# Four-layer transformer with pooled mixer, cross-attention and gated feed-forward blocks

A Trainium2 kernel in Tile, and a series of changes to it. Each change is traced through the code, then its result is given.

The weights stream by DMA as 282 chunks of 2048 columns through `stage`, and `split_next` turns each half into a rounded part on ScalarE and a remainder on VectorE. TensorE forms each weight product from high and low parts in PSUM banks of `pu` (3) and `psd` (5), while the residual `x` stays in SBUF. Normalisation, attention, convolution and gating are written as generators kept in `side`; `tick` resumes those that are due in spawn order, in `fm` after each 128-column weight block, and `pos` counts those blocks. In `ffn_layer` a `gate` generator scales a bank by `r`, applies a causal three-tap convolution, silu and a product, and stores the result in high and low parts for the down projection. `run` works under `manual_schedule()`, and semaphores between engines follow from the tracked reads and writes of each tile.

## The inputs

The reference program's inputs, by name, type and shape:

~~~text
x: float32 [1, 256, 1024]
rel_bias: float32 [32, 16]
attn_norm: float32 [4, 1024]
ffn_norm: float32 [4, 1024]
w_o: float32 [4, 1024, 1024]
da_w_qkv: float32 [2, 1024, 3072]
da_lambda: float32 [2, 4, 64]
da_subln: float32 [2, 128]
sb_w_qkv: float32 [1, 1024, 3072]
sw_w_qkv: float32 [1, 1024, 1536]
sw_sinks: float32 [1, 16]
ffn_w_up: float32 [4, 1024, 5504]
ffn_conv_w: float32 [4, 3, 5504]
ffn_conv_b: float32 [4, 5504]
ffn_w_down: float32 [4, 2752, 1024]
final_norm: float32 [1024]
mem_2: float32 [1, 256, 1024]
ffn1_pre_g_2: float32 [1, 1024]
ffn1_w_gate_2: float32 [1, 1024, 2816]
ffn1_w_up_2: float32 [1, 1024, 2816]
ffn1_w_down_2: float32 [1, 2816, 1024]
ffn1_post_g_2: float32 [1, 1024]
mix_pre_g_2: float32 [1, 1024]
w_in_2: float32 [1, 1024, 2048]
pool_w_2: float32 [1, 4, 128, 128]
pool_scale_2: float32 [1, 512]
w_out_2: float32 [1, 1024, 1024]
mix_post_g_2: float32 [1, 1024]
xa_pre_g_2: float32 [1, 1024]
mem_g_2: float32 [1, 1024]
xa_wq_2: float32 [1, 1024, 1024]
xa_wkv_2: float32 [1, 1024, 2048]
xa_wo_2: float32 [1, 1024, 1024]
xa_post_g_2: float32 [1, 1024]
ffn2_pre_g_2: float32 [1, 1024]
ffn2_w_gate_2: float32 [1, 1024, 2816]
ffn2_w_up_2: float32 [1, 1024, 2816]
ffn2_w_down_2: float32 [1, 2816, 1024]
ffn2_post_g_2: float32 [1, 1024]
~~~

## The kernel

This version passes the check below. Parts that the changes do not touch are left out, as marked.

~~~python
import math
from contextlib import ExitStack, contextmanager
import numpy as np
import concourse.bacc as bacc
import concourse.bass as bass
import concourse.tile as tile
from concourse import bass_utils, mybir
F32 = mybir.dt.float32
F32R = mybir.dt.float32r
AF = mybir.ActivationFunctionType
OP = mybir.AluOpType
AX = mybir.AxisListType
PSUM = bass.MemoryType.PSUM
DRAM = bass.MemoryType.DRAM
P = 128
T = 256
D = 1024
KT = 8
DEPTH = 4
D_FF = 2752
D_FF2 = 2816
NEG = -1e30
EPS = 1e-6
N_UNITS = 564
N_CHUNKS = N_UNITS // 2
PLAN = [
# ... lines 27 to 29 left out
    dict(steps=(13, 8, 6, 4, 11, 8), last=(15, 8, 6, 0, 8, 2), q=(2, 8), k=(1, 8), q_hi="A", k_hi="A", k_lo="AA",
         norm="VVAV"),
    dict(steps=(14, 15, 11, 0, 9, 3, 9, 2, 9, 1, 12), last=(18, 7, 9, 1, 4, 0, 7, 11, 5, 1, 6), q=(2, 4), k=(6, 2),
         q_hi="A", k_hi="V", k_lo="AA"),
]
MIX_PLAN = dict(steps=(7, 13, 9, 7, 19, 1), last=(6, 17, 9, 10, 2, 7), norm="VVVV")
R_WAIT = (0, 4)
AHEAD = (3, 4, 4, 4)
XA_STEPS = (0, 13, 3, 6)
PACE = dict(mix=13, xa=8, ffn2=3)
NORM_AT = (24, 12, 16, 11)
V_AT = (6, 5, 4, 6)
POST_AT = (4, 3)
LAG = (9, 7, 8, 9)
WARM = 12
DIRECT_LAG = 7
GAINS = (
    ["attn_norm%d" % i for i in range(DEPTH)] + ["ffn_norm%d" % i for i in range(DEPTH)]
    + ["final_norm", "ffn1_pre_g_2", "ffn1_post_g_2", "mix_pre_g_2", "mix_post_g_2", "xa_pre_g_2",
       "mem_g_2", "xa_post_g_2", "ffn2_pre_g_2", "ffn2_post_g_2"]
)
GAIN_COL = {n: KT * i for i, n in enumerate(GAINS)}
SUBLN_COL = KT * len(GAINS)
PSCALE_COL = SUBLN_COL + 2
SINK_COL = PSCALE_COL + 4
CONV_COL = SINK_COL + 32
N_UP = 43
N_VEC = CONV_COL + DEPTH * 4 * N_UP
SW_HEADS = []
for _p in range(2):
    for _r in range(4):
        SW_HEADS.append((8 * _p + _r, 8 * _p + 4 + _r))
def up_cols(i):
    if i < 21:
        return [np.arange(128 * i, 128 * i + 128), np.arange(D_FF + 128 * i, D_FF + 128 * i + 128)]
    a = np.arange(128 * 21, D_FF)
    return [np.concatenate([a, D_FF + a])]
def t5_bucket(dist):
    d = np.maximum(dist, 0)
    large = 16 + (np.log(np.maximum(d, 1).astype(np.float32) / 16) / math.log(8.0) * 16).astype(np.int32)
    return np.where(d < 16, d, np.minimum(large, 31))
class Act:
    def __init__(self, hl, stacked=None):
        self.hl, self.h, self.l, self.done, self.stacked = hl, hl[:, 0], hl[:, 1], set(), stacked
class Net:
    def __init__(self, tc, ctx, A):
# ... lines 76 to 80 left out
        pool = lambda n, b, **k: ctx.enter_context(tc.tile_pool(name=n, bufs=b, **k))
# ... lines 82 to 84 left out
        self.wsp = pool("wsp", 5)
        self.tmp = pool("tmp", 2)
        self.pu = pool("pu", 3, space=PSUM)
        self.psd = pool("psd", 5, space=PSUM)
# ... lines 89 to 92 left out
        self.n_split = 0
        self.chunks = {}
        self.wunits = {}
        self.AHEAD = 3
# ... lines 97 to 99 left out
        self.bt_bufs = 3
        self.lag = LAG[0]
        self.v_at = 5
    def dma_to(self, c):
        while self.n_dma <= min(c, N_CHUNKS - 1):
            i = self.n_dma
            t = self.stage.tile([P, 2048], F32, tag="stage", name="stage")
            if i == 0:
                for q in range(4):
                    qs = slice(q * 512, q * 512 + 512)
                    self.nc.sync.dma_start(out=t[:, qs], in_=self.A["w"][i, :, qs])
                    if q == 2:
                        j = 2 * q
                        self.nc.sync.dma_start(out=self.x[:, j:j + 2], in_=self.A["xT"][:, j:j + 2])
            else:
                n = 2 if i == 1 else 1
                for q in range(n):
                    qs = slice(q * 2048 // n, (q + 1) * 2048 // n)
                    self.nc.sync.dma_start(out=t[:, qs], in_=self.A["w"][i, :, qs])
                    if i == 1 and q == 0:
                        self.nc.sync.dma_start(out=self.x[:, 6:8], in_=self.A["xT"][:, 6:8])
            self.chunks[i] = t
            self.n_dma += 1
    def split_to(self, u):
        while self.n_split <= min(u, N_UNITS - 1):
            self.dma_to(self.n_split // 2 + 3)
            gen = self.split_next(1024, self.lag)
            self.spawn(gen, next(gen))
    def split_next(self, step, lag=0):
        nc = self.nc
        i = self.n_split
        src = self.chunks[i // 2][:, (i % 2) * 1024:(i % 2) * 1024 + 1024]
        hi = self.wsp.tile([P, 1024], F32R, tag="whi", name="whi")
        lo = self.wsp.tile([P, 1024], F32R, tag="wlo", name="wlo")
        self.wunits[i] = (hi, lo)
        self.n_split += 1
        for o in range(0, 1024, step):
            s = slice(o, o + step)
            nc.scalar.activation(hi[:, s], src[:, s], AF.Copy)
            if lag:
                yield lag
            nc.vector.tensor_tensor(lo[:, s], src[:, s], hi[:, s].bitcast(F32), OP.subtract)
            yield 0
    def take(self, n=1):
        u, o = divmod(self.pos, 8)
        assert o + n <= 8
        if o <= 4 < o + n or o == 4:
            self.split_to(u + self.AHEAD)
            self.wunits.pop(u - 1, None)
        self.pos += n
        hi, lo = self.wunits[u]
        return hi[:, o * 128:(o + n) * 128], lo[:, o * 128:(o + n) * 128]
    def wblock(self, name, idx, rows, cols):
        self.rec.append((name, idx, rows, cols))
        return self.take(1)
    def mm(self, out, lhsT, rhs, start, stop):
        self.nc.tensor.matmul(out, lhsT, rhs, start=start, stop=stop, skip_group_check=True)
    def fm(self, specs, act, kts, first=True, last=True, rows=None, wide=False):
        ah, al = act.h, act.l
        for kt in kts:
            rw = rows[kt] if rows is not None else np.arange(128 * kt, 128 * kt + 128)
            while kt not in act.done:
                self.tick(act)
            for out, name, idx, cols, clear in specs:
                hi, lo = self.wblock(name, idx, rw, cols)
                start, stop = first and clear and kt == kts[0], last and kt == kts[-1]
                if wide:
                    if kt == act.stacked:
                        self.mm(out[:, 0], hi, ah[:, kt], start, False)
                        self.mm(out[:, 0], lo, al[:, kt], False, stop)
                    else:
                        self.mm(out, hi, act.hl[:, :, kt], start, False)
                        self.mm(out[:, 0], lo, ah[:, kt], False, stop)
                else:
                    self.mm(out, hi, ah[:, kt], start, False)
                    self.mm(out, hi, al[:, kt], False, False)
                    self.mm(out, lo, ah[:, kt], False, stop)
                self.tick()
    def tm(self, outs, name, idx, cols, act):
        ah, al = act.h, act.l
        n = len(cols) // 128
        shared = n == 2
        for kt in range(KT):
# ... lines 183 to 186 left out
            for t in range(2):
                ts = slice(128 * t, 128 * t + 128)
                self.mm(outs[t], ah[:, kt, ts], hi, kt == 0 and not (shared and t), False)
                self.mm(outs[t], al[:, kt, ts], hi, False, False)
                self.mm(outs[t], ah[:, kt, ts], lo, False, kt == KT - 1)
            self.tick()
    def spawn(self, gen, delay=0, act=None):
        self.side.append([self.pos + delay, gen, act])
    def tick(self, force=False):
        for item in list(self.side):
            if item in self.side and (force is True or item[0] <= self.pos or force and item[2] is force):
                try:
                    item[0] = self.pos + next(item[1])
                except StopIteration:
                    self.side.remove(item)
    def drain(self):
        while self.side:
            self.tick(True)
    def ubank(self):
        return self.pu.tile([P, 512], F32, tag="u", name="u")
    def sbank(self):
        return self.psd.tile([P, 512], F32, tag="s", name="s")
    def gain(self, name, j):
        c = GAIN_COL[name] + j
        return self.vec[:, c:c + 1]
    def pin(self):
        self.nc.scalar.preload_act_table_set("natural_log_exp_and_others")
    def zero(self, out):
        rows, n = out.shape[0], out.shape[-1]
        src = self.ones[P - rows:, 0:1].to_broadcast([rows, n])
        self.nc.scalar.activation(out, src, AF.Copy, scale=0.0)
    def exp_ln(self, out, in_, func, **kw):
        self.nc.scalar.activation(out, in_, func, **kw)
    def silu(self, out, in_):
        self.nc.scalar.activation(out, in_, AF.Silu)
    def new_act(self, tag="xt", pool=None):
        pool = pool or self.res
        return Act(pool.tile([P, 2, KT, T], F32R, tag=tag, name=tag))
    def scaled_split(self, act, j, src, gcol):
        nc = self.nc
        h, l = act.h, act.l
        act.done.add(j)
        nc.scalar.activation(h[:, j], src, AF.Copy, scale=gcol)
        nc.vector.scalar_tensor_tensor(l[:, j], src, gcol, h[:, j].bitcast(F32), op0=OP.mult, op1=OP.subtract)
    def sumsq(self, j, src, n=KT, scale=None, key="ss", late=False):
        nc = self.nc
        kw = {} if scale is None else {"scale": scale}
        if j == 0:
            self.acc[key] = self.tmp.tile([P, T], F32, tag="acc" + key, name="acc" + key, bufs=1)
            nc.scalar.activation(self.acc[key], src, AF.Square, **kw)
            return lambda: None
        sq = self.tmp.tile([P, T], F32, tag="sq", name="sq")
# ... lines 239 to 243 left out
        def add():
            nc.vector.tensor_tensor(self.acc[key], self.acc[key], sq, OP.add)
            self.summed[key] = j + 1
        return add
    def ones_sum(self, acc):
        ps = self.sbank()
        self.mm(ps[:, :T], self.ones, acc, True, self.late is None)
        if self.late is not None:
            self.mm(ps[:, :T], self.ones, self.late, False, True)
            self.late = None
        return ps[:, :T]
    def rsqrt_of(self, out, src, scale):
        nc = self.nc
        ln = self.tmp.tile([P, T], F32, tag="ln", name="ln", bufs=1)[:, 0:out.shape[-1]]
        self.exp_ln(ln, src, AF.Ln, scale=scale, bias=self.eps)
        self.exp_ln(out, ln, AF.Exp, scale=-0.5)
    def norm_r(self, key="ss"):
        r = self.tmp.tile([P, T], F32, tag="r", name="r")
        if key == "direct":
            self.rsqrt_of(r, self.total, 1.0 / D)
            return r
        assert self.summed.pop(key) == KT
        self.rsqrt_of(r, self.ones_sum(self.acc[key]), 1.0 / D)
        return r
    def start_norm(self, f=None, tok=False, delay=10, wait=0):
        self.r = self.rq = self.rtok = None
        def gen():
            while self.summed.get("ss") != KT:
                yield 1
            yield wait
            self.r = self.norm_r()
            if f is not None:
                self.rq = self.tmp.tile([P, T], F32, tag="rq", name="rq", bufs=1)
                self.nc.scalar.activation(self.rq, self.r, AF.Copy, scale=f)
            yield 8
            if tok:
                self.rtok = self.tok_r(self.r)
        self.spawn(gen(), delay)
    def start_direct(self):
        self.r = None
        def gen():
            while self.total is None:
                yield 1
            self.r = self.norm_r("direct")
        self.spawn(gen(), 8)
    def tok_r(self, r):
        ps = self.sbank()
        for t in range(2):
            self.nc.tensor.transpose(ps[:, 128 * t:128 * t + 128], r[:, 128 * t:128 * t + 128], self.ident)
        rt = self.tmp.tile([P, 2], F32, tag="rtok", name="rtok")
        self.nc.vector.tensor_copy(rt, ps[:, 0:T].rearrange("p (t c) -> p t c", t=2)[:, :, 0])
        return rt
    def feed(self, act, j, g, split=True):
        nc, src, gcol = self.nc, self.x[:, j], self.gain(g, j)
        nc.scalar.activation(act.h[:, j], src, AF.Copy, scale=gcol)
        add = self.sumsq(j, src)
        def low():
            nc.vector.scalar_tensor_tensor(act.l[:, j], src, gcol, act.h[:, j].bitcast(F32), op0=OP.mult,
                                           op1=OP.subtract)
            act.done.add(j)
            add()
            yield 0
        self.spawn(low(), 1, act)
# ... lines 307 to 310 left out
        def step(cs, i):
            self.fm([(at(c), name, idx, cols[c], c % 2 == 0) for c in cs], act, order[i:i + 1], i == 0, i == KT - 1,
                    rows=rows)
# ... lines 314 to 325 left out
    def residual_evac(self, act, g):
        def evac(c, ps):
            self.nc.vector.tensor_tensor(self.x[:, c], self.x[:, c], ps, OP.add)
            self.feed(act, c, g)
        return evac
    def copy(self, e, out, in_):
        if e == "A":
            self.nc.scalar.activation(out, in_, AF.Copy)
        else:
            self.nc.vector.tensor_copy(out, in_)
    def q_parts(self, pool, ps):
        q = self.scaled(pool, ps, self.rq, "q", 2)
        plan = self.plan
        qs = pool.tile([P, 2, T], F32R, tag="qs", name="qs")
        def gen():
            self.copy(plan["q_hi"], qs, q.unsqueeze(1).to_broadcast([P, 2, T]))
            yield plan["q"][1]
            for j in range(2):
                own, other = slice(64 * j, 64 * j + 64), slice(64 - 64 * j, 128 - 64 * j)
                nc = self.nc
                nc.vector.tensor_tensor(qs[other, j], q[own], qs[own, j].bitcast(F32), OP.subtract)
            self.made[id(qs)] = qs
        self.spawn(gen(), plan["q"][0])
        return qs
    def k_parts(self, pool, ps, tag="", bufs=2):
        k = self.scaled(pool, ps, self.r, "k", 2)
        plan = self.plan
        ks = pool.tile([P, 2, T], F32R, tag="ks" + tag, name="ks" + tag, bufs=bufs)
        kl = self.klow[self.n_klow % len(self.klow)]
        self.n_klow += 1
        def gen():
            self.copy(plan["k_hi"], ks, k.unsqueeze(1).to_broadcast([P, 2, T]))
            yield plan["k"][1]
            for j in range(2):
                own, other = slice(64 * j, 64 * j + 64), slice(64 - 64 * j, 128 - 64 * j)
                self.nc.vector.tensor_tensor(kl[own, j], k[own], ks[own, j].bitcast(F32), OP.subtract)
                self.copy(plan["k_lo"][j], ks[other, j], ks[own, j])
            self.made[id(ks)] = ks
        self.spawn(gen(), plan["k"][0])
        return ks, kl
    def parts_made(self, q, k):
        while id(q) not in self.made or id(k[0]) not in self.made:
            yield 1
    def head_product(self, out, j, q, queries, k, keys, keys_first=False):
        own = slice(64 * j, 64 * j + 64)
        if isinstance(k, tuple):
# ... lines 372 to 379 left out
    def scores(self, pool, qT, kT, khalf, bt, init):
        nc = self.nc
        s = pool.tile([P, 2, 384], F32, tag="s", name="s")
        mx = pool.tile([P, 4], F32, tag="mx", name="mx")
# ... lines 384 to 394 left out
        nm = pool.tile([P, 4], F32, tag="nm", name="nm")
        sm = pool.tile([P, 4], F32, tag="sm", name="sm")
# ... lines 397 to 404 left out
    def transposed(self, pool, a, ps):
        for i, o in ((0, 0), (1, 128), (2, 256)):
            self.nc.tensor.transpose(ps[:, o:o + 128], a[:, o:o + 128], self.ident)
    def load_bias(self, pool, kind, chans):
        bt = pool.tile([P, 2, 256], F32, tag="bt", name="bt", bufs=self.bt_bufs)
        c0, c1 = chans
        if kind == "alibi":
            self.nc.sync.dma_start(out=bt, in_=self.A["alibi"][c0:c0 + 2].rearrange("h p c -> p h c"))
            return bt
        src = self.bt_d[kind]
        src = src[c0:c1 + 1:c1 - c0]
        self.nc.sync.dma_start(out=bt, in_=src.rearrange("h p c -> p h c"))
        return bt
    def da_head(self, pool, oT, h, slot, q, k, vget):
# ... lines 419 to 426 left out
        rs = pool.tile([P, 4], F32, tag="rs", name="rs")
        nc.vector.reciprocal(rs, sm)
        nc.vector.tensor_scalar(rs[:, 2:4], rs[:, 2:4], self.nlam[:, slot:slot + 1], None, op0=OP.mult)
        a = pool.tile([P, 384], F32, tag="a", name="a")
# ... lines 431 to 439 left out
        aT = pool.tile([P, 384], F32, tag="aT", name="aT")
# ... lines 441 to 449 left out
        sq = pool.tile([P, T], F32, tag="osq", name="osq")
# ... lines 451 to 455 left out
        ro = pool.tile([P, T], F32, tag="ro", name="ro")
        self.rsqrt_of(ro, ss, 1.0 / 128)
        yield steps[7]
        f = pool.tile([P, T], F32, tag="of", name="of")
# ... lines 460 to 465 left out
    def sb_block(self, pool, oT, b, q, k, vget):
        nc = self.nc
        steps = self.plan["last" if b == 7 else "steps"][1:]
        zm = pool.tile([P, 2, 384], F32, tag="s", name="zm")
        e = pool.tile([P, 2, 384], F32, tag="e", name="e")
        sp = pool.tile([P, 2, 384], F32, tag="sp", name="sp")
        sh = pool.tile([P, 2, 384], F32R, tag="sh", name="sh")
        sl = pool.tile([P, 2, 384], F32R, tag="sl", name="sl")
# ... lines 474 to 489 left out
        aT = pool.tile([P, 2, 384], F32, tag="aT2", name="aT2")
# ... lines 491 to 515 left out
    def sm_block(self, pool, oT, b, q, k, vget, sinks, nxt, last):
# ... lines 517 to 527 left out
        if sinks is not None:
            es = pool.tile([P, 4], F32, tag="es", name="es")
# ... lines 530 to 534 left out
        rs = pool.tile([P, 4], F32, tag="rs", name="rs")
# ... lines 536 to 545 left out
        aT = pool.tile([P, 2, 384], F32, tag="aT2", name="aT2")
# ... lines 547 to 556 left out
    def scaled(self, pool, ps, r, tag, bufs=4):
        t = pool.tile([P, T], F32, tag=tag, name=tag, bufs=bufs)
        self.scaled_ins = self.nc.vector.tensor_tensor(t, ps, r, OP.mult).ins
        return t
    def v_unit(self, vs, i, pool, name, idx, c0, xt, bufs=2):
# ... lines 562 to 564 left out
        v = pool.tile([P, 2, 256], F32, tag="v", name="v", bufs=bufs)
        for t in range(2):
            self.nc.scalar.activation(v[:, t], outs[t], AF.Copy, scale=self.rtok[:, t:t + 1])
        def ready():
            vs[i] = v
            yield 0
        self.spawn(ready(), self.v_at)
    def wide_unit(self, bank, name, idx, cols, act, kts=tuple(range(KT)), rows=None):
        out = bank.rearrange("p (a t) -> p a t", a=2)
        self.fm([(out, name, idx, cols, True)], act, kts, rows=rows, wide=True)
        return out
    def unit(self, name, idx, cols, act, kts=tuple(range(KT)), rows=None):
        u = self.ubank()
        self.fm([(u[:, :T], name, idx, cols, True)], act, kts, rows=rows)
        return u[:, :T]
    def units(self, name, idx, cols, act, kts=tuple(range(KT)), rows=None):
        us = [self.ubank()[:, :T] for _ in cols]
        self.fm([(u, name, idx, c, True) for u, c in zip(us, cols)], act, kts, rows=rows)
        return us
    def attn_layer(self, layer, xt):
        nc = self.nc
        mixer, slot = layer % 3, layer // 3
        self.plan = PLAN[layer]
        self.v_at = V_AT[layer]
        self.lag = LAG[layer]
        self.AHEAD = AHEAD[layer]
        with ExitStack() as st:
            pool = st.enter_context(self.tc.tile_pool(name="attn%d" % layer, bufs=2))
            oT = self.new_act("o", st.enter_context(self.tc.tile_pool(name="attno%d" % layer, bufs=1)))
            name = ("da_w_qkv", "sb_w_qkv", "sw_w_qkv")[mixer]
            blk = lambda c: np.arange(c, c + 128)
            self.start_norm(0.125, True, NORM_AT[layer])
            if layer == 0:
                self.spawn(self.small_constants(), 30)
            vs = {}
            rows = None
            if mixer == 2:
                self.bts = {b: self.load_bias(pool, 1, SW_HEADS[b]) for b in range(2)}
                vget = lambda b: vs.get(0) and (vs[0], 128 * (b // 4))
                def nxt(b):
                    if b + 2 < 8:
                        self.bts[b + 2] = self.load_bias(pool, 1, SW_HEADS[b + 2])
                def block(b, ps):
                    q = self.q_parts(pool, ps)
                    sk = self.vec[:, SINK_COL + 4 * b:SINK_COL + 4 * b + 4]
                    plan = self.plan["last" if b == 7 else "steps"]
                    self.spawn(self.sm_block(pool, oT, b, q, kk[b // 4], vget, sk, nxt, b == 7), plan[0], oT)
                rows = [np.concatenate([np.arange(64 * h, 64 * h + 64) for h in SW_HEADS[b]]) for b in range(8)]
                k0, k1, q0 = self.units(name, slot, [blk(D), blk(D + 128), rows[0]], xt)
                kk = [self.k_parts(pool, k, str(i), 1) for i, k in enumerate((k0, k1))]
                block(0, q0)
                self.v_unit(vs, 0, pool, name, slot, D + 256, xt)
                for b in range(1, 8):
                    block(b, self.unit(name, slot, rows[b], xt))
            else:
                vget = lambda h: vs.get(h // 2) and (vs[h // 2], 128 * (h % 2))
                if layer == 0:
                    self.bts = {}
                    self.spawn(self.bias_tables(pool), 2)
                    banks = [self.ubank(), self.ubank()]
                    self.tm(banks, name, slot, np.arange(2 * D, 2 * D + 512), xt)
                    def first_v():
                        v = pool.tile([P, 2, 512], F32, tag="v0", name="v0", bufs=1)
                        for t in range(2):
                            nc.scalar.activation(v[:, t], banks[t], AF.Copy, scale=self.rtok[:, t:t + 1])
                        vs.update({i: v[:, :, 256 * i:256 * i + 256] for i in range(2)})
                        yield 0
                    self.spawn(first_v(), 11)
                elif mixer == 0:
                    self.bts = {h: self.load_bias(pool, 0, (2 * h, 2 * h + 1)) for h in range(2)}
                for h in range(8):
                    cols = [blk(128 * h), blk(D + 128 * h)]
                    if h == 0 and layer == 0:
                        b = self.ubank()
                        q, k = b[:, :T], b[:, T:]
                        self.fm([(q, name, slot, cols[0], True), (k, name, slot, cols[1], False)], xt, range(KT))
                        q, k = self.q_parts(pool, q), self.k_parts(pool, k)
                    elif h == 0:
                        q, k = self.units(name, slot, cols, xt)
                        q, k = self.q_parts(pool, q), self.k_parts(pool, k)
# ... lines 645 to 647 left out
                    head = self.da_head(pool, oT, h, slot, q, k, vget) if mixer == 0 else self.sb_block(
                        pool, oT, h, q, k, vget)
                    self.spawn(head, self.plan["last" if h == 7 else "steps"][0], oT)
                    if h // 2 not in vs and h in (0, 2, 4, 7):
                        self.v_unit(vs, h // 2, pool, name, slot, 2 * D + 128 * (h // 2 * 2), xt, 3)
            xf = self.new_act()
            self.out_proj("w_o", layer, oT, rows, self.residual_evac(xf, "ffn_norm%d" % layer))
        return xf
    def ffn_layer(self, layer, xf, nxt):
        nc = self.nc
        name = "ffn_w_up"
        cv = lambda i, part, tap: self.vec[:, CONV_COL + ((layer * 4 + tap) * N_UP + 2 * i + part):][:, 0:1]
        with ExitStack() as st:
            pool = st.enter_context(self.tc.tile_pool(name="ffn%d" % layer, bufs=2))
            gp = st.enter_context(self.tc.tile_pool(name="ffng%d" % layer, bufs=1))
            ga = Act(gp.tile([P, 2, 22, T], F32R, tag="ghl", name="ghl"), 21)
            gh, gl = ga.h, ga.l
            gz = gl[:, 21]
            self.zero(gz[64:])
            ub = [gp.tile([P, 2, 258], F32, tag="ub%d" % i, name="ub%d" % i) for i in range(3)]
            for t in ub:
                nc.gpsimd.memset(t[:, :, 0:2], 0.0)
            self.lag = 6
            self.AHEAD = 4
            self.start_norm(delay=27)
            order = [0, 21] + list(range(1, 21))
            lead = [up_cols(0), up_cols(21)]
            banks = [self.ubank(), self.ubank()]
            def gate(n, i, bank):
                np_ = len(up_cols(i))
                m = P if np_ == 2 else 64
                while self.r is None:
                    yield 1
                u = ub[n % 3]
                nc.vector.tensor_tensor(
                    u[:, 0:np_, 2:258], bank[:, 0:np_ * T].rearrange("p (a t) -> p a t", t=T),
                    self.r.unsqueeze(1).to_broadcast([P, np_, T]), OP.mult)
                yield 2
                y = pool.tile([P, 2, T], F32, tag="y", name="y")
                for p in range(np_):
                    nc.scalar.activation(y[:, p], u[:, p, 2:258], AF.Identity, scale=cv(i, p, 2), bias=cv(i, p, 3))
                def taps(p):
                    for tap in (1, 0):
                        nc.vector.scalar_tensor_tensor(y[:, p], u[:, p, tap:tap + T], cv(i, p, tap), y[:, p],
                                                       op0=OP.mult, op1=OP.add)
                yield 2
                taps(0)
                yield 1
                gs = pool.tile([P, T], F32, tag="gs", name="gs")
                self.silu(gs[:m], y[:m, 0])
                if np_ == 2:
                    taps(1)
                yield 4
                g = pool.tile([P, T], F32, tag="g", name="g")
                if np_ == 2:
                    nc.vector.tensor_tensor(g, gs, y[:, 1], OP.mult)
                else:
                    nc.scalar.activation(g[:64], y[64:128, 0], AF.Copy)
                    nc.vector.tensor_tensor(g[:64], gs[:64], g[:64], OP.mult)
                nc.scalar.activation(gh[:m, i], g[:m], AF.Copy)
                if np_ == 1:
                    nc.scalar.activation(gz[:64], g[:64], AF.Copy)
                if n == 21:
                    self.pin()
                yield 4
                low = gl[:, i] if np_ == 2 else gh[64:, i]
                nc.vector.tensor_tensor(low, g[:m], gh[:m, i].bitcast(F32), OP.subtract)
                ga.done.add(i)
            def start(n, i, bank, delay=0):
                gen = gate(n, i, bank)
                self.spawn(gen, delay or next(gen), ga)
            self.fm([(b[:, p * T:p * T + T], name, layer, cols, p == 0)
                     for b, parts in zip(banks, lead) for p, cols in enumerate(parts)], xf, range(KT))
            for n, i in enumerate(order):
                if n >= 2:
                    bank = self.ubank()
                    for p, cols in enumerate(up_cols(i)):
                        self.fm([(bank[:, p * T:p * T + T], name, layer, cols, True)], xf, range(KT))
                    start(n, i, bank)
                else:
                    start(n, i, banks[n], 8 * n)
            xn = self.new_act()
            rows = [np.arange(128 * kt, 128 * kt + 128) for kt in range(21)]
            rows.append(np.tile(np.arange(128 * 21, D_FF), 2))
            def after(c, ps):
                for n in range(2):
                    nc.vector.tensor_tensor(self.x[:, c], self.x[:, c], ps[:, n], OP.add)
                nxt(xn, c)
            self.down("ffn_w_down", layer, ga, order, after, rows)
            self.lag = 4
        return xn
    def down(self, name, idx, act, order, after, rows=None):
        cols = [np.arange(128 * c, 128 * c + 128) for c in range(KT)]
        outs = [self.ubank().rearrange("p (a t) -> p a t", a=2) for _ in range(2)]
        self.fm([(out, name, idx, c, True) for out, c in zip(outs, cols)], act, order, rows=rows, wide=True)
        for c in range(2):
            after(c, outs[c])
        for c in range(2, KT):
            after(c, self.wide_unit(self.ubank(), name, idx, cols[c], act, order, rows))
    def swiglu(self, tag, xt, rget, down):
        nc = self.nc
        with ExitStack() as st:
            pool = st.enter_context(self.tc.tile_pool(name=tag, bufs=2))
            gp = st.enter_context(self.tc.tile_pool(name=tag + "g", bufs=1))
            ga = Act(gp.tile([P, 2, 22, T], F32R, tag="ghl", name="ghl"))
            gh, gl = ga.h, ga.l
            self.lag = 6
            rget()
            names = ["%s_%s_2" % (tag, w) for w in ("w_gate", "w_up")]
            blk = lambda i: np.arange(128 * i, 128 * i + 128)
            pair = lambda: [b.rearrange("p (a t) -> p a t", a=2) for b in (self.ubank(), self.sbank())]
            def gate(i, outs):
                u = pool.tile([P, 2, T], F32, tag="u", name="u")
                for p in range(2):
                    nc.scalar.activation(u[:, p], outs[p][:, 1], AF.Copy)
                yield 1
                for p in range(2):
                    nc.vector.tensor_tensor(u[:, p], outs[p][:, 0], u[:, p], OP.add)
                while self.r is None:
                    yield 1
                nc.vector.tensor_tensor(u, u, self.r.unsqueeze(1).to_broadcast([P, 2, T]), OP.mult)
                yield 3
                gs = pool.tile([P, T], F32, tag="gs", name="gs")
                self.silu(gs, u[:, 0])
                yield 3
                g = pool.tile([P, T], F32, tag="g", name="g")
                nc.vector.tensor_tensor(g, gs, u[:, 1], OP.mult)
                nc.scalar.activation(gh[:, i], g, AF.Copy)
                if i == 21:
                    self.pin()
                yield 3
                nc.vector.tensor_tensor(gl[:, i], g, gh[:, i].bitcast(F32), OP.subtract)
                ga.done.add(i)
            lead = [pair(), pair()]
            self.fm([(lead[i][p], names[p], 0, blk(i), True) for i in range(2) for p in range(2)], xt, range(KT),
                    wide=True)
            for i in range(22):
                if i < 2:
                    self.spawn(gate(i, lead[i]), 7 * i, ga)
                else:
                    outs = pair()
                    for p in range(2):
                        self.fm([(outs[p], names[p], 0, blk(i), True)], xt, range(KT), wide=True)
                    gen = gate(i, outs)
                    self.spawn(gen, next(gen), ga)
            down(ga)
            self.lag = 4
    def wide_evac(self, evac):
        def after(c, ps):
            t = self.tmp.tile([P, T], F32, tag="ln", name="ln", bufs=1)
            self.nc.scalar.activation(t, ps[:, 1], AF.Copy)
            self.nc.vector.tensor_tensor(t, ps[:, 0], t, OP.add)
            evac(c, t)
        return after
    def post_evac(self, gcol, late=False):
        def after(c, ps):
            add = self.sumsq(c, ps, key="post", late=late)
            self.nc.scalar.activation(self.f[:, c], ps, AF.Copy, scale=gcol(c))
            add()
        return after
    def post_apply(self, act, g, pace, direct=False):
        nc = self.nc
        if direct:
            total = self.sbank()[:, 0:T]
            warm = self.sbank()
        r = self.norm_r("post")
# ... lines 814 to 817 left out
        def apply(c):
            nc.vector.tensor_tensor(self.f[:, c], self.f[:, c], r, OP.mult)
            nc.vector.tensor_tensor(self.x[:, c], self.x[:, c], self.f[:, c], OP.add)
# ... lines 821 to 829 left out
    def direct_feed(self, act, c, g, total):
        nc = self.nc
        self.scaled_split(act, c, self.x[:, c], self.gain(g, c))
        sq = self.tmp.tile([P, T], F32, tag="sq", name="sq")
        nc.scalar.activation(sq, self.x[:, c], AF.Square)
        def add():
            self.mm(total, self.ones, sq, c == 0, c == KT - 1)
            if c == KT - 1:
                self.total = total
            yield 0
# ... lines 840 to 853 left out
    def finish(self, act, out):
        nc = self.nc
        y = self.x.rearrange("p c t -> p (c t)").rearrange("p (t d) -> p t d", t=2)
        ss = self.fp.tile([P, 2, 2], F32, tag="fss", name="fss")
        st = self.fp.tile([P, 2], F32, tag="fst", name="fst")
        ah, al = act.h, act.l
        name = "ffn2_w_down_2"
        def product(bank, t, kt, parts):
            hi, lo = parts
            ts = slice(128 * t, 128 * t + 128)
            self.mm(bank, ah[:, kt, ts], hi, kt == 0, False)
            self.mm(bank, al[:, kt, ts], hi, False, False)
            self.mm(bank, ah[:, kt, ts], lo, False, kt == 21)
        def evac(bank, t, h):
            sq = self.fp.tile([P, 512], F32, tag="fsq", name="fsq")
            nc.scalar.activation(sq, bank, AF.Square, accum_out=ss[:, t, h:h + 1])
            if h == 1:
                r = st[:, t:t + 1]
                nc.vector.tensor_tensor(r, ss[:, t, 0:1], ss[:, t, 1:2], OP.add)
                self.rsqrt_of(r, r, 1.0 / D)
            cs = slice(512 * h, 512 * h + 512)
            nc.vector.scalar_tensor_tensor(y[:, t, cs], bank, 0.5, self.grow[:, cs], op0=OP.mult, op1=OP.mult)
        def last(t):
            r = st[:, t:t + 1]
            a, x = y[:, t], self.xk[:, t]
            nc.scalar.activation(a[:, 0:256], a[:, 0:256], AF.Copy, scale=r)
            nc.gpsimd.tensor_tensor(a[:, 0:256], a[:, 0:256], x[:, 0:256], OP.add)
            for c0, c1 in ((256, 640), (640, 1024)):
                nc.vector.scalar_tensor_tensor(a[:, c0:c1], a[:, c0:c1], r, x[:, c0:c1], op0=OP.mult, op1=OP.add)
                nc.sync.dma_start(out=out[t, :, c0:c1], in_=a[:, c0:c1])
            (nc.scalar if t else nc.sync).dma_start(out=out[t, :, 0:256], in_=a[:, 0:256])
# ... lines 885 to 911 left out
                    def rmem():
                        self.rmem = self.norm_r("mem")
                        yield 6
                        self.rmtok = self.tok_r(self.rmem)
# ... lines 916 to 926 left out
    def pool_group(self, pool, oT, g, ps):
        nc = self.nc
        p = pool.tile([P, 272], F32, tag="pp", name="pp")
        nc.gpsimd.memset(p[:, 0:16], 0.0)
        nc.vector.tensor_tensor(p[:, 16:272], ps, self.r, OP.mult)
        ic = pool.tile([P, T], F32, tag="ic", name="ic", bufs=1)
# ... lines 933 to 935 left out
        for i in range(g + 1):
            sh = 1 << i
            dst = pool.tile([P, 272], F32, tag="ps%d" % (i % 2), name="ps%d" % (i % 2), bufs=1)
# ... lines 939 to 941 left out
        d = pool.tile([P, T], F32, tag="pd", name="pd", bufs=1)
# ... lines 943 to 955 left out
        def nxt(b):
            if b + 2 < 4:
                self.bts[b + 2] = self.load_bias(pool, "alibi", (2 * b + 4, 2 * b + 5))
# ... lines 959 to 973 left out
    def xa_head(self, pool, oT, h, q):
# ... lines 975 to 980 left out
        mx = pool.tile([P, 4], F32, tag="mx", name="mx")
        sm = pool.tile([P, 4], F32, tag="sm", name="sm")
        rs = pool.tile([P, 4], F32, tag="rs", name="rs")
        s = pool.tile([P, 2, 256], F32, tag="s", name="s")
# ... lines 985 to 998 left out
        aT = pool.tile([P, 2, 256], F32, tag="aT2", name="aT2")
# ... lines 1000 to 1012 left out
    def xa(self, xt, pool, oT):
        blk = lambda n: np.arange(128 * n, 128 * n + 128)
        for h in range(4):
            ps = self.units("xa_wq_2", 0, [blk(2 * h), blk(2 * h + 1)], xt)
            q = [self.scaled(pool, p, self.rq, "q", 5) for p in ps]
            self.spawn(self.xa_head(pool, oT, h, q), XA_STEPS[0], oT)
    def prelude(self, small):
        nc, A, c = self.nc, self.A, self.const
        tile_ = lambda n, s, d=F32: c.tile(s, d, name=n)
        self.x = self.res.tile([P, KT, T], F32, name="x")
        self.vec = tile_("vec", [P, N_VEC])
        self.oh = small.tile([32, 400], F32, name="oh")
        self.mk = small.tile([16, 2, 384], F32, name="mk")
        self.rv = small.tile([16, 2, 384], F32, name="rv")
        self.lamt = small.tile([64, 4, 2], F32, name="lamt")
        self.lprod = small.tile([64, 4], F32, name="lprod")
        self.tri = small.tile([P, P], F32, name="tri")
# ... lines 1030 to 1067 left out
    def bias_rows(self, pb):
        nc = self.nc
        self.rows_d = self.dram.tile([2, 16, 384], F32, name="rows_d")
        self.bt_d = self.dram.tile([2, 16, P, 256], F32, name="bt_d")
        nc.vector.tensor_tensor(self.rv[:, 0], pb[:16, 0:384], self.mk[:, 0], OP.add)
        nc.sync.dma_start(out=self.rows_d[0], in_=self.rv[:, 0])
        self.dma_to(3)
        self.toeplitz(0, 0, 4)
    def bias_tables(self, pool):
        self.bts[0] = self.load_bias(pool, 0, (0, 1))
        yield 16
        self.bts[1] = self.load_bias(pool, 0, (2, 3))
        self.toeplitz(0, 4, 8)
        yield 24
        self.toeplitz(0, 8, 16)
    def window_rows(self):
        self.nc.vector.tensor_tensor(self.rv[:, 1], self.rv[:, 0], self.mk[:, 1], OP.add)
        self.nc.sync.dma_start(out=self.rows_d[1], in_=self.rv[:, 1])
        self.toeplitz(1, 0, 16)
    def toeplitz(self, n, c0, c1):
        first = self.rows_d[n, c0]
        src = bass.AP(tensor=first.tensor, offset=first.offset + 127, ap=[[384, c1 - c0], [-1, P], [1, 256]])
        self.nc.sync.dma_start(out=self.bt_d[n, c0:c1], in_=src)
    def small_constants(self):
# ... lines 1092 to 1097 left out
        ls = self.tmp.tile([P, 4], F32, tag="ls", name="ls", bufs=1)
# ... lines 1099 to 1121 left out
    def final_feed(self, act, j):
        x = self.x[:, j]
        self.scaled_split(act, j, x, self.gfin[:, j:j + 1])
        self.sumsq(j, x)()
        self.sumsq(j, x, scale=self.gain("final_norm", j), key="fin")()
    def start_final(self):
        self.r = None
        self.spawn(self.final_r(), 10)
    def final_r(self):
# ... lines 1131 to 1133 left out
        t = self.tmp.tile([P, T], F32, tag="fin", name="fin", bufs=1)
        nc.vector.tensor_tensor(t, ss, r, OP.mult)
        nc.vector.tensor_tensor(t, t, r, OP.mult)
        rr = self.tmp.tile([P, T], F32, tag="rr", name="rr", bufs=1)
# ... lines 1138 to 1144 left out
    def run(self, out):
        with self.tc.manual_schedule(), ExitStack() as low:
            pool = low.enter_context(self.tc.tile_pool(name="low", bufs=1))
            self.klow = [pool.tile([P, 2, T], F32R, name="klow%d" % i) for i in range(2)]
            self.n_klow = 0
            with self.tc.tile_pool(name="small", bufs=1) as small:
                xt = self.prelude(small)
                xf = self.attn_layer(0, xt)
            self.body(xf, out, low)
    def body(self, xf, out, low):
        nc = self.nc
        def nxt_of(layer):
            if layer + 1 < DEPTH:
                return lambda act, c: self.feed(act, c, "attn_norm%d" % (layer + 1))
            return self.final_feed
# ... lines 1160 to 1164 left out
        with ExitStack() as st:
            b2 = st.enter_context(self.tc.tile_pool(name="b2", bufs=1))
            self.f = b2.tile([P, KT, T], F32, name="f")
            mp = st.enter_context(self.tc.tile_pool(name="mt", bufs=1))
            self.mt = self.new_act("mt", mp)
            def load_mem():
                ms = {}
                for j in range(KT + 1):
                    if j < KT:
                        ms[j] = mp.tile([P, T], F32, tag="mem", name="mem", bufs=2)
# ... lines 1175 to 1185 left out
            with ExitStack() as s2:
                kv = s2.enter_context(self.tc.tile_pool(name="kv", bufs=1))
                self.mK = kv.tile([P, KT, T], F32, name="mK")
                self.mV = kv.tile([P, 2, D], F32, name="mV")
                xm = self.new_act()
                self.spawn(self.post_apply(xm, "mix_pre_g_2", PACE["mix"]), POST_AT[0], xm)
                self.start_norm(0.125, True, wait=R_WAIT[0])
                self.mem_units(0, 8)
                oT = self.new_act("o", kv)
                with self.tc.tile_pool(name="mix", bufs=2) as pool:
# ... lines 1196 to 1203 left out
                with self.tc.tile_pool(name="xa", bufs=2) as pool:
# ... lines 1205 to 1209 left out
            self.fp = st.enter_context(self.tc.tile_pool(name="fin", bufs=1))
            self.grow = self.fp.tile([P, D], F32, name="grow")
# ... lines 1212 to 1237 left out
def feature_major(a):
    return np.ascontiguousarray(a.reshape(T, KT, P).transpose(2, 1, 0))
def kernel(**inputs):
# ... lines 1241 to 1269 left out
    A = {}
    for n, a in arrays.items():
        A[n] = nc.dram_tensor(n, a.shape, F32, kind="ExternalInput").ap()
    A["w"] = nc.dram_tensor("w", (N_CHUNKS, P, 2048), F32, kind="ExternalInput").ap()
    out = nc.dram_tensor("out", (2, P, D), F32, kind="ExternalOutput").ap()
# ... lines 1275 to 1288 left out
~~~

## The check

Each version is built for the chip and then run in the instruction-level simulator with its race detector on. The run must end, and the outputs must be finite and agree with the reference within bounds. A version can fail by a data race (a PSUM bank conflict among them), a semaphore race, a deadlock, NaN or inf, wrong values, a read of memory that it has not written, or a refusal by the build. The simulator fills memory that was never written with NaN and refuses most reads of bytes that still belong to an earlier tile. Tile gives a tile its slot at its first write; tiles of one tag take their slots in the order in which the code first writes them, while other ready work may be reordered; a deadlock over slots is found when the kernel is built.

## Change 1, to the kernel above

~~~diff
--- before.py
+++ after.py
@@ -42,6 +42,12 @@
 POST_AT = (4, 3)
 LAG = (9, 7, 8, 9)
 WARM = 12
+SWITCH = 30
+FFN_NORM = (6, 2, 4)
+WIDE = ((1,) * 22, (0,) * 22)
+FFN_STEPS = (2, 2, 2, 1, 4, 4, 0)
+FFN_LAG = 6
+FFN_R = 27
 DIRECT_LAG = 7
 GAINS = (
     ["attn_norm%d" % i for i in range(DEPTH)] + ["ffn_norm%d" % i for i in range(DEPTH)]
@@ -667,38 +673,47 @@
             ub = [gp.tile([P, 2, 258], F32, tag="ub%d" % i, name="ub%d" % i) for i in range(3)]
             for t in ub:
                 nc.gpsimd.memset(t[:, :, 0:2], 0.0)
-            self.lag = 6
+            self.lag = FFN_LAG
             self.AHEAD = 4
-            self.start_norm(delay=27)
+            self.start_norm(delay=FFN_R)
             order = [0, 21] + list(range(1, 21))
             lead = [up_cols(0), up_cols(21)]
-            banks = [self.ubank(), self.ubank()]
-            def gate(n, i, bank):
+            bank = lambda p: self.ubank() if p else self.sbank()
+            ys = {}
+            def part(n, i, p, out):
                 np_ = len(up_cols(i))
                 m = P if np_ == 2 else 64
-                while self.r is None:
-                    yield 1
                 u = ub[n % 3]
-                nc.vector.tensor_tensor(
-                    u[:, 0:np_, 2:258], bank[:, 0:np_ * T].rearrange("p (a t) -> p a t", t=T),
-                    self.r.unsqueeze(1).to_broadcast([P, np_, T]), OP.mult)
-                yield 2
-                y = pool.tile([P, 2, T], F32, tag="y", name="y")
-                for p in range(np_):
-                    nc.scalar.activation(y[:, p], u[:, p, 2:258], AF.Identity, scale=cv(i, p, 2), bias=cv(i, p, 3))
-                def taps(p):
-                    for tap in (1, 0):
-                        nc.vector.scalar_tensor_tensor(y[:, p], u[:, p, tap:tap + T], cv(i, p, tap), y[:, p],
-                                                       op0=OP.mult, op1=OP.add)
-                yield 2
-                taps(0)
-                yield 1
-                gs = pool.tile([P, T], F32, tag="gs", name="gs")
-                self.silu(gs[:m], y[:m, 0])
-                if np_ == 2:
-                    taps(1)
-                yield 4
-                g = pool.tile([P, T], F32, tag="g", name="g")
+                wide = len(out.shape) == 3
+                if n <= SWITCH:
+                    while self.r is None:
+                        yield 1
+                    nc.vector.tensor_tensor(u[:, p, 2:258], out, self.r, OP.mult)
+                elif wide:
+                    nc.scalar.activation(u[:, p, 2:258], out[:, 1], AF.Copy)
+                    yield FFN_STEPS[0]
+                    nc.vector.tensor_tensor(u[:, p, 2:258], out[:, 0], u[:, p, 2:258], OP.add)
+                else:
+                    nc.scalar.activation(u[:, p, 2:258], out, AF.Copy)
+                yield FFN_STEPS[1]
+                if p == 0:
+                    ys[n] = pool.tile([P, 2, T], F32, tag="y", name="y")
+                y = ys[n][:, p]
+                nc.scalar.activation(y, u[:, p, 2:258], AF.Identity, scale=cv(i, p, 2), bias=cv(i, p, 3))
+                yield FFN_STEPS[2]
+                for tap in (1, 0):
+                    nc.vector.scalar_tensor_tensor(y, u[:, p, tap:tap + T], cv(i, p, tap), y, op0=OP.mult, op1=OP.add)
+                    if tap:
+                        yield FFN_STEPS[6]
+                if p == 0:
+                    yield FFN_STEPS[3]
+                    gs = ys[n, "s"] = pool.tile([P, T], F32, tag="gs", name="gs")
+                    self.silu(gs[:m], y[:m])
+                if p < np_ - 1:
+                    return
+                yield FFN_STEPS[4]
+                gs, y = ys.pop((n, "s")), ys.pop(n)
+                g = pool.tile([P, T], F32, tag="g", name="g", bufs=3)
                 if np_ == 2:
                     nc.vector.tensor_tensor(g, gs, y[:, 1], OP.mult)
                 else:
@@ -709,23 +724,43 @@
                     nc.scalar.activation(gz[:64], g[:64], AF.Copy)
                 if n == 21:
                     self.pin()
-                yield 4
+                yield FFN_STEPS[5]
                 low = gl[:, i] if np_ == 2 else gh[64:, i]
                 nc.vector.tensor_tensor(low, g[:m], gh[:m, i].bitcast(F32), OP.subtract)
                 ga.done.add(i)
-            def start(n, i, bank, delay=0):
-                gen = gate(n, i, bank)
+            def start(n, i, p, out, delay=0):
+                gen = part(n, i, p, out)
                 self.spawn(gen, delay or next(gen), ga)
-            self.fm([(b[:, p * T:p * T + T], name, layer, cols, p == 0)
-                     for b, parts in zip(banks, lead) for p, cols in enumerate(parts)], xf, range(KT))
+            xs = self.new_act("xs", gp)
+            def normed_input():
+                while self.r is None:
+                    yield 1
+                yield FFN_NORM[0]
+                for kt in range(KT):
+                    g = self.gain("ffn_norm%d" % layer, kt)
+                    xr = self.tmp.tile([P, T], F32, tag="rq", name="xr", bufs=1)
+                    nc.vector.tensor_tensor(xr, self.x[:, kt], self.r, OP.mult)
+                    nc.scalar.activation(xs.h[:, kt], xr, AF.Copy, scale=g)
+                    yield FFN_NORM[1]
+                    nc.vector.scalar_tensor_tensor(xs.l[:, kt], xr, g, xs.h[:, kt].bitcast(F32), op0=OP.mult,
+                                                   op1=OP.subtract)
+                    xs.done.add(kt)
+                    del xr
+                    yield FFN_NORM[2]
+            self.spawn(normed_input(), 30, xs)
+            outs = [[bank(p)[:, 0:T] for p in range(len(parts))] for parts in lead]
+            self.fm([(o, name, layer, cols, True) for os, parts in zip(outs, lead) for o, cols in zip(os, parts)],
+                    xf, range(KT))
             for n, i in enumerate(order):
-                if n >= 2:
-                    bank = self.ubank()
-                    for p, cols in enumerate(up_cols(i)):
-                        self.fm([(bank[:, p * T:p * T + T], name, layer, cols, True)], xf, range(KT))
-                    start(n, i, bank)
-                else:
-                    start(n, i, banks[n], 8 * n)
+                for p, cols in enumerate(up_cols(i)):
+                    if n < 2:
+                        start(n, i, p, outs[n].pop(0), 8 * n + 3 * p)
+                        continue
+                    wide = n > SWITCH and WIDE[p][n]
+                    o = bank(p)
+                    o = o.rearrange("p (a t) -> p a t", a=2) if wide else o[:, 0:T]
+                    self.fm([(o, name, layer, cols, True)], xs if n > SWITCH else xf, range(KT), wide=wide)
+                    start(n, i, p, o)
             xn = self.new_act()
             rows = [np.arange(128 * kt, 128 * kt + 128) for kt in range(21)]
             rows.append(np.tile(np.arange(128 * 21, D_FF), 2))
~~~

The change evacuates each half of an FFN unit in its own generator and PSUM bank, and adds a normalised input `xs` that `SWITCH = 30` leaves unread. Two things are to be checked: whether each early unit's `y` gets one of two slots without waiting on work that itself waits for that write, and whether `xs` fits in SBUF beside every pool open in `ffn_layer`.

Count `self.pos` from `self.start_norm(delay=FFN_R)`. Three lead products of 8 blocks end at 24, and `self.r` is set in tick 28. Unit 0's parts scale `u` at 28 and write its `y` from 30. Part 1 runs taps at 32 and 33, yields 4, and issues `nc.vector.tensor_tensor(g, gs, y[:, 1], OP.mult)` at 37. Unit 1 first writes its `y` at 34. Unit 2's part 0 starts at 32, issues its Identity into a third `y` at 34, and its first tap at 36.

Tag `y` has two slots, held by units 0 and 1. Unit 2's Identity waits for unit 0's slot, and that slot for the multiply of 37. The multiply stands on VectorE behind unit 2's tap of 36, and the tap waits for that Identity. Under `manual_schedule()` queue order is code order, and the Trainium skill's page "PSUM — Partial Sum Buffer" calls the VectorE queue strict FIFO. Unit 1's slot is read until 42.

`xs` takes 2 × 8 × 256 × 4 = 16384 bytes per partition beside 45056 for `ghl`; no wait in this circle depends on them.

Verdict: it deadlocks.

Result: the version deadlocked.

~~~text
DeadlockException: Deadlock detected!
Tile y_1932 (needed by I-1933, InstActivation from kernel.py::702) is waiting for a slot of tag 'y' (without tag= or offset=, a tile's tag is its name) of pool 'ffn0' (bufs=2); all of that tag's slots are held by y_1905, y_1929.
Tile stage_2041 (needed by I-2042, InstDMACopy from kernel.py::124) is waiting for a slot of tag 'stage' (without tag= or offset=, a tile's tag is its name) of pool 'stage' (bufs=4); all of that tag's slots are held by stage_1737, stage_1797, stage_1857, stage_1945.
If the tiles on a line above must be live at the same time, raise bufs= for their tag or give some of them another tag.
  line 1310, in kernel: with tile.TileContext(nc) as tc, ExitStack() as ctx:
~~~

## Change 2, to the kernel above

~~~diff
--- before.py
+++ after.py
@@ -42,6 +42,7 @@
 POST_AT = (4, 3)
 LAG = (9, 7, 8, 9)
 WARM = 12
+SWITCH = 5
 DIRECT_LAG = 7
 GAINS = (
     ["attn_norm%d" % i for i in range(DEPTH)] + ["ffn_norm%d" % i for i in range(DEPTH)]
@@ -672,16 +673,21 @@
             self.start_norm(delay=27)
             order = [0, 21] + list(range(1, 21))
             lead = [up_cols(0), up_cols(21)]
-            banks = [self.ubank(), self.ubank()]
-            def gate(n, i, bank):
+            bank = lambda p: (self.sbank() if p else self.ubank()).rearrange("p (a t) -> p a t", a=2)
+            def gate(n, i, outs, normed):
                 np_ = len(up_cols(i))
                 m = P if np_ == 2 else 64
-                while self.r is None:
-                    yield 1
                 u = ub[n % 3]
-                nc.vector.tensor_tensor(
-                    u[:, 0:np_, 2:258], bank[:, 0:np_ * T].rearrange("p (a t) -> p a t", t=T),
-                    self.r.unsqueeze(1).to_broadcast([P, np_, T]), OP.mult)
+                for p, o in enumerate(outs):
+                    nc.scalar.activation(u[:, p, 2:258], o[:, 1], AF.Copy)
+                yield 1
+                for p, o in enumerate(outs):
+                    nc.vector.tensor_tensor(u[:, p, 2:258], o[:, 0], u[:, p, 2:258], OP.add)
+                if not normed:
+                    while self.r is None:
+                        yield 1
+                    nc.vector.tensor_tensor(u[:, 0:np_, 2:258], u[:, 0:np_, 2:258],
+                                            self.r.unsqueeze(1).to_broadcast([P, np_, T]), OP.mult)
                 yield 2
                 y = pool.tile([P, 2, T], F32, tag="y", name="y")
                 for p in range(np_):
@@ -713,19 +719,35 @@
                 low = gl[:, i] if np_ == 2 else gh[64:, i]
                 nc.vector.tensor_tensor(low, g[:m], gh[:m, i].bitcast(F32), OP.subtract)
                 ga.done.add(i)
-            def start(n, i, bank, delay=0):
-                gen = gate(n, i, bank)
+            def start(n, i, outs, delay=0, normed=False):
+                gen = gate(n, i, outs, normed)
                 self.spawn(gen, delay or next(gen), ga)
-            self.fm([(b[:, p * T:p * T + T], name, layer, cols, p == 0)
-                     for b, parts in zip(banks, lead) for p, cols in enumerate(parts)], xf, range(KT))
+            def normed_input(kt):
+                xr, g = self.tmp.tile([P, T], F32, tag="rq", name="rq", bufs=1), self.gain("ffn_norm%d" % layer, kt)
+                nc.vector.tensor_tensor(xr, self.x[:, kt], self.r, OP.mult)
+                yield 0
+                nc.scalar.activation(xf.h[:, kt], xr, AF.Copy, scale=g)
+                yield 1
+                nc.vector.scalar_tensor_tensor(xf.l[:, kt], xr, g, xf.h[:, kt].bitcast(F32), op0=OP.mult,
+                                               op1=OP.subtract)
+                xf.done.add(kt)
+                yield 0
+            first = [[bank(p) for p in range(len(parts))] for parts in lead]
+            self.fm([(o, name, layer, cols, True) for outs, parts in zip(first, lead) for o, cols in zip(outs, parts)],
+                    xf, range(KT), wide=True)
             for n, i in enumerate(order):
                 if n >= 2:
-                    bank = self.ubank()
-                    for p, cols in enumerate(up_cols(i)):
-                        self.fm([(bank[:, p * T:p * T + T], name, layer, cols, True)], xf, range(KT))
-                    start(n, i, bank)
+                    outs = [bank(p) for p in range(2)]
+                    normed = n > SWITCH
+                    for p, (o, cols) in enumerate(zip(outs, up_cols(i))):
+                        for kt in range(KT):
+                            self.fm([(o, name, layer, cols, True)], xf, [kt], kt == 0, kt == KT - 1, wide=True)
+                            if n == SWITCH and p == 1:
+                                xf.done.discard(kt)
+                                self.spawn(normed_input(kt), 0, xf)
+                    start(n, i, outs, normed=normed)
                 else:
-                    start(n, i, banks[n], 8 * n)
+                    start(n, i, first[n], 8 * n)
             xn = self.new_act()
             rows = [np.arange(128 * kt, 128 * kt + 128) for kt in range(21)]
             rows.append(np.tile(np.arange(128 * 21, D_FF), 2))
~~~

The change makes the FFN up products wide and, after unit `SWITCH`, rewrites `xf` in place with the normalised input. Two things are to be checked: whether every `xr` can take the single `rq` slot although successive `normed_input` generators interleave, and whether each `xf` block is rewritten only after its last unnormalised product and before its first normalised one.

Let block 0 of unit 5's second part end at position b, so block `kt` ends at b + `kt`. `self.spawn(normed_input(kt), 0, xf)` follows each block. Generator 0 writes its `xr` on VectorE in tick b + 1, issues the ScalarE copy into `xf.h` in tick b + 2, and after `yield 1` reads `xr` in `nc.vector.scalar_tensor_tensor` in tick b + 3. Generator 1 is spawned at b + 1 and writes its own `xr` in tick b + 2.

Tag `rq` has one slot, held by generator 0's `xr` until the read of b + 3. Generator 1's multiply waits for that slot, yet it stands ahead of that read on VectorE, whose queue is strict FIFO by the Trainium skill's page "PSUM — Partial Sum Buffer". The read cannot start, the slot is never released, and the circle is closed.

Unit 5's `p == 1` loop holds the last unnormalised product of each block. `xf.done.discard(kt)` comes after it, and unit 6 meets `while kt not in act.done`, so the rewriting of `xf` is placed correctly. The single slot decides.

Verdict: it deadlocks.

Result: the version deadlocked.

~~~text
DeadlockException: Deadlock detected!
Tile rq_2105 (needed by I-2106, InstTensorTensor from kernel.py::727) is waiting for a slot of tag 'rq' (without tag= or offset=, a tile's tag is its name) of pool 'tmp' (bufs=1); all of that tag's slots are held by rq_2100.
Tile stage_2198 (needed by I-2199, InstDMACopy from kernel.py::119) is waiting for a slot of tag 'stage' (without tag= or offset=, a tile's tag is its name) of pool 'stage' (bufs=4); all of that tag's slots are held by stage_1905, stage_1980, stage_2042, stage_2113.
If the tiles on a line above must be live at the same time, raise bufs= for their tag or give some of them another tag.
  line 1297, in kernel: with tile.TileContext(nc) as tc, ExitStack() as ctx:
~~~

## Change 3, to the kernel above

~~~diff
--- before.py
+++ after.py
@@ -42,6 +42,8 @@
 POST_AT = (4, 3)
 LAG = (9, 7, 8, 9)
 WARM = 12
+G1 = 2
+SWITCH = 5
 DIRECT_LAG = 7
 GAINS = (
     ["attn_norm%d" % i for i in range(DEPTH)] + ["ffn_norm%d" % i for i in range(DEPTH)]
@@ -672,16 +674,21 @@
             self.start_norm(delay=27)
             order = [0, 21] + list(range(1, 21))
             lead = [up_cols(0), up_cols(21)]
-            banks = [self.ubank(), self.ubank()]
-            def gate(n, i, bank):
+            bank = lambda p: (self.sbank() if p else self.ubank()).rearrange("p (a t) -> p a t", a=2)
+            def gate(n, i, outs, normed):
                 np_ = len(up_cols(i))
                 m = P if np_ == 2 else 64
-                while self.r is None:
-                    yield 1
                 u = ub[n % 3]
-                nc.vector.tensor_tensor(
-                    u[:, 0:np_, 2:258], bank[:, 0:np_ * T].rearrange("p (a t) -> p a t", t=T),
-                    self.r.unsqueeze(1).to_broadcast([P, np_, T]), OP.mult)
+                for p, o in enumerate(outs):
+                    nc.scalar.activation(u[:, p, 2:258], o[:, 1], AF.Copy)
+                yield G1
+                for p, o in enumerate(outs):
+                    nc.vector.tensor_tensor(u[:, p, 2:258], o[:, 0], u[:, p, 2:258], OP.add)
+                if not normed:
+                    while self.r is None:
+                        yield 1
+                    nc.vector.tensor_tensor(u[:, 0:np_, 2:258], u[:, 0:np_, 2:258],
+                                            self.r.unsqueeze(1).to_broadcast([P, np_, T]), OP.mult)
                 yield 2
                 y = pool.tile([P, 2, T], F32, tag="y", name="y")
                 for p in range(np_):
@@ -691,12 +698,11 @@
                         nc.vector.scalar_tensor_tensor(y[:, p], u[:, p, tap:tap + T], cv(i, p, tap), y[:, p],
                                                        op0=OP.mult, op1=OP.add)
                 yield 2
+                taps(1)
                 taps(0)
                 yield 1
                 gs = pool.tile([P, T], F32, tag="gs", name="gs")
                 self.silu(gs[:m], y[:m, 0])
-                if np_ == 2:
-                    taps(1)
                 yield 4
                 g = pool.tile([P, T], F32, tag="g", name="g")
                 if np_ == 2:
@@ -713,19 +719,34 @@
                 low = gl[:, i] if np_ == 2 else gh[64:, i]
                 nc.vector.tensor_tensor(low, g[:m], gh[:m, i].bitcast(F32), OP.subtract)
                 ga.done.add(i)
-            def start(n, i, bank, delay=0):
-                gen = gate(n, i, bank)
+            def start(n, i, outs, delay=0, normed=False):
+                gen = gate(n, i, outs, normed)
                 self.spawn(gen, delay or next(gen), ga)
-            self.fm([(b[:, p * T:p * T + T], name, layer, cols, p == 0)
-                     for b, parts in zip(banks, lead) for p, cols in enumerate(parts)], xf, range(KT))
+            def normed_input(kt):
+                xr, g = self.tmp.tile([P, T], F32, tag=("rq", "rr")[kt % 2], name="xr", bufs=1), self.gain("ffn_norm%d" % layer, kt)
+                nc.vector.tensor_tensor(xr, self.x[:, kt], self.r, OP.mult)
+                yield 0
+                nc.scalar.activation(xf.h[:, kt], xr, AF.Copy, scale=g)
+                yield 1
+                nc.vector.scalar_tensor_tensor(xf.l[:, kt], xr, g, xf.h[:, kt].bitcast(F32), op0=OP.mult,
+                                               op1=OP.subtract)
+                xf.done.add(kt)
+            first = [[bank(p) for p in range(len(parts))] for parts in lead]
+            self.fm([(o, name, layer, cols, True) for outs, parts in zip(first, lead) for o, cols in zip(outs, parts)],
+                    xf, range(KT), wide=True)
             for n, i in enumerate(order):
                 if n >= 2:
-                    bank = self.ubank()
-                    for p, cols in enumerate(up_cols(i)):
-                        self.fm([(bank[:, p * T:p * T + T], name, layer, cols, True)], xf, range(KT))
-                    start(n, i, bank)
+                    outs = [bank(p) for p in range(2)]
+                    normed = n > SWITCH
+                    for p, (o, cols) in enumerate(zip(outs, up_cols(i))):
+                        for kt in range(KT):
+                            self.fm([(o, name, layer, cols, True)], xf, [kt], kt == 0, kt == KT - 1, wide=True)
+                            if n == SWITCH and p == 1:
+                                xf.done.discard(kt)
+                                self.spawn(normed_input(kt), 0, xf)
+                    start(n, i, outs, normed=normed)
                 else:
-                    start(n, i, banks[n], 8 * n)
+                    start(n, i, first[n], 8 * n)
             xn = self.new_act()
             rows = [np.arange(128 * kt, 128 * kt + 128) for kt in range(21)]
             rows.append(np.tile(np.arange(128 * 21, D_FF), 2))
~~~

The change makes the FFN up products wide, normalises `xf` in place after `SWITCH` through two alternating `xr` tags, and runs `taps(1)` then `taps(0)` before `silu`. Two things are to be checked: whether `taps(1)` reads only written parts of `y` and `u` when `np_` is 1, and whether each `xr` slot is free when the `normed_input` generator two later first writes it.

`order[1]` is 21, and `up_cols(21)` returns one list, so unit 1 has `np_` equal to 1, one bank in `outs`, and `u = ub[1]`, which no earlier unit used. Two kinds of writes reach that tile: `nc.gpsimd.memset(t[:, :, 0:2], 0.0)` in both parts, and columns 2 to 257 of part 0. `taps(1)` now runs without the `np_ == 2` guard. Its first operation reads `u[:, 1, 1:257]`; column 1 is zero, and columns 2 to 256 of part 1 were never written. The second input, `y[:, 1]`, is unwritten too, because the Identity loop covers part 0 alone; `u` is the first input of that instruction. On a chip the garbage would land in `y[:, 1]`, which nothing but these taps reads in a one-part unit, so only the simulator's rule is broken.

Generators `kt` and `kt + 2` share an `xr` tag. With block 0 ending at b, the former's last read and the latter's first write both fall in tick b + `kt` + 3, and `tick` walks `side` in spawn order, so the read is queued first on VectorE. That place holds.

Verdict: it reads memory that it has not written, or goes out of bounds.

Result: the version read memory that it had not written, or went out of bounds.

~~~text
RuntimeError: Attempt to read data for sbuf tensor ub1_1771 (id: 275) accessed memory that's potentially conflicting with
  - o_221 (line 226, 
~~~

## Change 4, to the kernel above

~~~diff
--- before.py
+++ after.py
@@ -42,6 +42,8 @@
 POST_AT = (4, 3)
 LAG = (9, 7, 8, 9)
 WARM = 12
+G1 = 2
+SWITCH = 5
 DIRECT_LAG = 7
 GAINS = (
     ["attn_norm%d" % i for i in range(DEPTH)] + ["ffn_norm%d" % i for i in range(DEPTH)]
@@ -672,22 +674,27 @@
             self.start_norm(delay=27)
             order = [0, 21] + list(range(1, 21))
             lead = [up_cols(0), up_cols(21)]
-            banks = [self.ubank(), self.ubank()]
-            def gate(n, i, bank):
+            bank = lambda p: (self.sbank() if p else self.ubank()).rearrange("p (a t) -> p a t", a=2)
+            def gate(n, i, outs, normed):
                 np_ = len(up_cols(i))
                 m = P if np_ == 2 else 64
-                while self.r is None:
-                    yield 1
                 u = ub[n % 3]
-                nc.vector.tensor_tensor(
-                    u[:, 0:np_, 2:258], bank[:, 0:np_ * T].rearrange("p (a t) -> p a t", t=T),
-                    self.r.unsqueeze(1).to_broadcast([P, np_, T]), OP.mult)
+                for p, o in enumerate(outs):
+                    nc.scalar.activation(u[:, p, 2:258], o[:, 1], AF.Copy)
+                yield G1
+                for p, o in enumerate(outs):
+                    nc.vector.tensor_tensor(u[:, p, 2:258], o[:, 0], u[:, p, 2:258], OP.add)
+                if not normed:
+                    while self.r is None:
+                        yield 1
+                    nc.vector.tensor_tensor(u[:, 0:np_, 2:258], u[:, 0:np_, 2:258],
+                                            self.r.unsqueeze(1).to_broadcast([P, np_, T]), OP.mult)
                 yield 2
                 y = pool.tile([P, 2, T], F32, tag="y", name="y")
                 for p in range(np_):
                     nc.scalar.activation(y[:, p], u[:, p, 2:258], AF.Identity, scale=cv(i, p, 2), bias=cv(i, p, 3))
-                def taps(p):
-                    for tap in (1, 0):
+                def taps(tap):
+                    for p in range(np_):
                         nc.vector.scalar_tensor_tensor(y[:, p], u[:, p, tap:tap + T], cv(i, p, tap), y[:, p],
                                                        op0=OP.mult, op1=OP.add)
                 yield 2
@@ -695,8 +702,6 @@
                 yield 1
                 gs = pool.tile([P, T], F32, tag="gs", name="gs")
                 self.silu(gs[:m], y[:m, 0])
-                if np_ == 2:
-                    taps(1)
                 yield 4
                 g = pool.tile([P, T], F32, tag="g", name="g")
                 if np_ == 2:
@@ -713,19 +718,34 @@
                 low = gl[:, i] if np_ == 2 else gh[64:, i]
                 nc.vector.tensor_tensor(low, g[:m], gh[:m, i].bitcast(F32), OP.subtract)
                 ga.done.add(i)
-            def start(n, i, bank, delay=0):
-                gen = gate(n, i, bank)
+            def start(n, i, outs, delay=0, normed=False):
+                gen = gate(n, i, outs, normed)
                 self.spawn(gen, delay or next(gen), ga)
-            self.fm([(b[:, p * T:p * T + T], name, layer, cols, p == 0)
-                     for b, parts in zip(banks, lead) for p, cols in enumerate(parts)], xf, range(KT))
+            def normed_input(kt):
+                xr, g = self.tmp.tile([P, T], F32, tag=("rq", "rr")[kt % 2], name="xr", bufs=1), self.gain("ffn_norm%d" % layer, kt)
+                nc.vector.tensor_tensor(xr, self.x[:, kt], self.r, OP.mult)
+                yield 0
+                nc.scalar.activation(xf.h[:, kt], xr, AF.Copy, scale=g)
+                yield 1
+                nc.vector.scalar_tensor_tensor(xf.l[:, kt], xr, g, xf.h[:, kt].bitcast(F32), op0=OP.mult,
+                                               op1=OP.subtract)
+                xf.done.add(kt)
+            first = [[bank(p) for p in range(len(parts))] for parts in lead]
+            self.fm([(o, name, layer, cols, True) for outs, parts in zip(first, lead) for o, cols in zip(outs, parts)],
+                    xf, range(KT), wide=True)
             for n, i in enumerate(order):
                 if n >= 2:
-                    bank = self.ubank()
-                    for p, cols in enumerate(up_cols(i)):
-                        self.fm([(bank[:, p * T:p * T + T], name, layer, cols, True)], xf, range(KT))
-                    start(n, i, bank)
+                    outs = [bank(p) for p in range(2)]
+                    normed = n > SWITCH
+                    for p, (o, cols) in enumerate(zip(outs, up_cols(i))):
+                        for kt in range(KT):
+                            self.fm([(o, name, layer, cols, True)], xf, [kt], kt == 0, kt == KT - 1, wide=True)
+                            if n == SWITCH and p == 1:
+                                xf.done.discard(kt)
+                                self.spawn(normed_input(kt), 0, xf)
+                    start(n, i, outs, normed=normed)
                 else:
-                    start(n, i, banks[n], 8 * n)
+                    start(n, i, first[n], 8 * n)
             xn = self.new_act()
             rows = [np.arange(128 * kt, 128 * kt + 128) for kt in range(21)]
             rows.append(np.tile(np.arange(128 * 21, D_FF), 2))
~~~

The change makes the FFN up products wide, normalises `xf` in place after `SWITCH`, and redefines `taps` to take a tap and loop over the parts. Two things are to be checked: whether the remaining calls of `taps` add both earlier taps to every part of `y`, and whether interleaved `normed_input` generators leave the `rq` and `rr` slots free for each new `xr`.

The convolution starts as `y[:, p]` equal to `u[:, p, 2:258]` times `cv(i, p, 2)` plus `cv(i, p, 3)`. In the version it starts from, `taps(p)` looped `for tap in (1, 0)`, and the calls `taps(0)` and, for two parts, `taps(1)` covered the parts. Now the argument is the tap and the loop is `for p in range(np_)`. The call `taps(1)` is removed with its guard, and the unchanged line `taps(0)` is the only call left. It adds `u[:, p, 0:256]` times `cv(i, p, 0)` for each part. The term `u[:, p, 1:257]` times `cv(i, p, 1)`, the previous token's share, is added for no part of any of the 22 units.

Generators `kt` and `kt + 2` share an `xr` tag. If block 0 of the switching product ends at b, generator `kt` last reads `xr` in tick b + `kt` + 3, and generator `kt + 2` first writes in that tick but later in `side`. Both are on VectorE, so the slot frees in order.

Every part of `y` that is used is finite but lacks one tap, and silu and the down projection carry that into `x` in all four layers.

Verdict: it gives wrong values.

Result: the version gave wrong values.

~~~text
output 0 (1, 256, 1024): relative error 6.313e-01 (under 2e-2 is asked for); farthest at (0, 195, 331): 3.5470941066741943 for -2.092557907104492
~~~
